# A change to a kernel

A Trainium2 kernel in raw Bass. Each change is traced through the code before it is run; then its result is given, and at the end why.

## The inputs

From the reference program:

~~~python
D_MODEL = 1024
BATCH = 1
SEQ = 256
DEPTH = 2
CHUNK = 64
BLOCK = 128
N_META = 16
PAD_FRONT = BLOCK - N_META
HEAD_DIM = 64
SB_WIDTH = D_MODEL // 2
SB_HEADS = SB_WIDTH // HEAD_DIM
RWKV_WIDTH = D_MODEL // 2
RWKV_HEADS = RWKV_WIDTH // HEAD_DIM
DECAY_RANK = max(32, round(1.8 * D_MODEL ** 0.5 / 32) * 32)
AAA_RANK = max(32, round(1.8 * D_MODEL ** 0.5 / 32) * 32)
MV_RANK = max(32, round(1.3 * D_MODEL ** 0.5 / 32) * 32)
GATE_RANK = max(32, round(0.6 * D_MODEL ** 0.8 / 32) * 32)
RWKV_COLS = 3 * RWKV_WIDTH + DECAY_RANK + AAA_RANK + GATE_RANK
RWKV_SPLITS = (RWKV_WIDTH, RWKV_WIDTH + DECAY_RANK, 2 * RWKV_WIDTH + DECAY_RANK,
               3 * RWKV_WIDTH + DECAY_RANK, 3 * RWKV_WIDTH + DECAY_RANK + AAA_RANK)
RWKV_GN_EPS = 64e-5
SWA_Q_HEADS = 8
SWA_KV_HEADS = 2
SWA_GROUPS = SWA_Q_HEADS // SWA_KV_HEADS
SWA_WIDTH = SWA_Q_HEADS * HEAD_DIM
SWA_KV_WIDTH = SWA_KV_HEADS * HEAD_DIM
WINDOW = 128
WINDOW_CHUNKS = WINDOW // CHUNK
N_BRANCH = 3
~~~

The reference program's inputs, by name, type and shape:

~~~text
x: float32 [1, 256, 1024]
meta_tokens: float32 [16, 1024]
rel_bias: float32 [32, 8]
norm_mix: float32 [2, 1024]
w_in: float32 [2, 1024, 7200]
tshift_mu: float32 [2, 1824]
rwkv_w0: float32 [2, 512]
rwkv_w2: float32 [2, 64, 512]
rwkv_a0: float32 [2, 512]
rwkv_a2: float32 [2, 64, 512]
rwkv_g2: float32 [2, 160, 512]
rwkv_k_k: float32 [2, 512]
rwkv_k_a: float32 [2, 512]
rwkv_r_k: float32 [2, 8, 64]
rwkv_ln_g: float32 [2, 512]
rwkv_ln_b: float32 [2, 512]
vres_mu: float32 [1, 1024]
vres_w1: float32 [1, 1024, 32]
vres_w2: float32 [1, 32, 512]
vres_b: float32 [1, 512]
sinks: float32 [2, 8]
w_proj_a: float32 [2, 512, 1024]
w_proj_b: float32 [2, 512, 1024]
w_proj_c: float32 [2, 512, 1024]
w_out: float32 [2, 1024, 1024]
norm_ffn: float32 [2, 1024]
dense_w_gate: float32 [1, 1024, 3584]
dense_w_up: float32 [1, 1024, 3584]
dense_w_down: float32 [1, 3584, 1024]
moe_router: float32 [1, 1024, 8]
moe_w_gate: float32 [1, 8, 1024, 3584]
moe_w_up: float32 [1, 8, 1024, 3584]
moe_w_down: float32 [1, 8, 3584, 1024]
norm_final: float32 [1024]
~~~

## The kernel

This version passes the check below. Parts that the changes do not touch are left out, as marked.

~~~python
from contextlib import ExitStack
import numpy as np
import concourse.bass as bass
from concourse import mybir
F32 = mybir.dt.float32
F32R = mybir.dt.float32r
I32 = mybir.dt.int32
U32 = mybir.dt.uint32
ALU = mybir.AluOpType
ACT = mybir.ActivationFunctionType
AX = mybir.AxisListType
P = 128
D = 1024
KT = D // P
SEQ, META = 256, 16
T = SEQ + META
DEPTH = 2
HD = 64
HALF = D // 2
NP_ = HALF // P
CH = 64
PADC = 48
TP = T + PADC
NCH = TP // CH
NXC = SEQ // CH
FF = 3584
FG = FF // 512
NE = 8
SLOTS = 128
PASSES = -(-SEQ // SLOTS)
N_IN = 7200
COL_R, COL_W, COL_K, COL_V, COL_A, COL_G = 1536, 2048, 2112, 2624, 3136, 3200
COL_CQ, COL_CK, COL_GATE = 3360, 3872, 4128
NBUCKET = 32
LINE = 336
LINE_TOP = T - 1
RING = 3
DENSE_BLOCKS = (range(0, 4), range(4, FG))
EPS = 1e-6
GN_EPS = 64e-5
DECAY_SCALE = -float(np.exp(-0.5))
QS = HD ** -0.5
CONST_COLS = {}
_at = 0
for _n, _w in (("ident", P), ("ones", P), ("headones", P), ("negsuffix", P), ("negones", P), ("negmask", P),
               ("before", P), ("sbmask", 432), ("level", 6 * CH), ("turned", CH), ("causal", 2 * CH),
               ("stack", CH), ("reset", TP), ("iota", 2 * P), ("iota8", NE), ("bucket", LINE)):
    CONST_COLS[_n] = (_at, _w)
    _at += _w
NCONST = _at
PARAM_COLS = {}
# ... lines 52 to 58 left out
NPARAM = _at
PER_LAYER = dict(
# ... lines 61 to 65 left out
MOE_ORDER = []
for _f in range(FG):
    MOE_ORDER += [("g", _f), ("u", _f)]
    if _f:
        MOE_ORDER.append(("d", _f - 1))
MOE_ORDER.append(("d", FG - 1))
def weight_chunks():
    out = []
    for l in range(DEPTH):
        for name, c0, n in (("Aq", 0, 512), ("Ak", 512, 512), ("Av", 1024, 512), ("Cq", COL_CQ, 512), ("Ckv", COL_CK, 256),
                            ("Br", COL_R, 512), ("Bk", COL_K, 512), ("Bv", COL_V, 512), ("Bx", COL_W, 288)):
            out.append((l, name, n))
        for h in range(2):
            out.append((l, f"E{h}", 512))
        for b in range(3):
            for h in range(2 if b else 0):
                out.append((l, f"G{b}{h}", 512))
            out.append((l, f"P{b}", 512))
        for h in range(2):
            out.append((l, f"O{h}", 512))
        if l == 0:
            for block in DENSE_BLOCKS:
                for f in block:
                    out += [(l, f"DG{f}", 512), (l, f"DU{f}", 512)]
                for f in block:
                    out.append((l, f"DD{f}", 512))
    return out
CHUNKS = weight_chunks()
CHUNK_AT = {}
# ... lines 95 to 98 left out
NWEIGHT = _at
def build_trunk(nc, x, meta, weights, experts, router, w2, a2, g2, vw1, vw2, rel_bias, consts, params, out):
# ... lines 101 to 112 left out
    BASE = halves
    line = nc.dram_tensor("bias_line", (NE, CH, LINE), F32, kind="Internal").ap()
    with ExitStack() as ctx:
        def sb(name, shape, dt=F32):
            return ctx.enter_context(nc.sbuf_tensor(name, shape, dt))
        sems = {}
        def S(name):
            if name not in sems:
                sems[name] = ctx.enter_context(nc.semaphore(name))
            return sems[name]
        def at(name, l, i):
            assert 0 <= i < PER_LAYER[name], name
            return l * PER_LAYER[name] + i + 1
# ... lines 126 to 135 left out
        vw2_sb = sb("vw2_sb", [32, HALF])
        router_sb = sb("router_sb", [P, KT, NE])
        relb = sb("relb", [NBUCKET, NE])
        lin = sb("lin", [NE, LINE])
        bias0 = sb("bias0", [P, 4, 80])
        biasb = sb("biasb", [P, 4, P])
# ... lines 142 to 147 left out
        VF = sb("VF", [P, NP_, TP])
# ... lines 149 to 151 left out
        def pinned(name, shape, offset):
            return nc.alloc_sbuf_tensor_at(name, shape, F32R, offset=offset)
# ... lines 154 to 157 left out
        WH = [pinned(f"WH{i}", [P, 2048], at1 + 4 * 2048 * 2 * i) for i in range(3)]
        WL = [pinned(f"WL{i}", [P, 2048], at1 + 4 * 2048 * (2 * i + 1)) for i in range(3)]
        XGH, XGL = [pinned(nm, [P, D], at2 + 4 * o) for nm, o in (("XGH", 8448), ("XGL", 9472))]
        HTH, HTL = [[pinned(f"{nm}{i}", [P, 512], at2 + 4 * (o + 512 * i)) for i in range(2)] for nm, o in (("HTH", 10496), ("HTL", 11520))]
        XL = pinned("XL", [P, KT, T + 1], at_xn)
        YL = [pinned("YL0", [P, NP_, T], at_ya), pinned("YL1", [P, NP_, TP], at2), pinned("YL2", [P, NP_, T], at_yc)]
        ML, XH = pinned("ML", [P, KT, T], at2 + 4 * 4 * TP), pinned("XH", [P, KT, T], at2 + 4 * (4 * TP + 2 * KT * T + 4 * T))
        YH = [pinned(f"YH{b}", [P, NP_, T], at2 + 4 * (4 * TP + 3 * KT * T + 4 * T + b * NP_ * T)) for b in range(3)]
        FXH = pinned("FXH", [P, KT, T], at2)
        FHH, FHL = [pinned(nm, [P, 16, T], at2 + 4 * (KT * T + i * 16 * T)) for i, nm in enumerate(("FHH", "FHL"))]
        PS = ctx.enter_context(nc.psum_tensor("PS", [P, 8, 512], F32))
        def C(name, lo=0, n=None):
            o, w = CONST_COLS[name]
            return cst[:, o + lo:o + (w if n is None else lo + n)]
        def prm_col(l, name, i):
            o, w = PARAM_COLS[name]
            return prm[:, l, o + i:o + i + 1]
        def carve(area, specs):
            got, o = [], 0
            for shape in specs:
# ... lines 178 to 181 left out
                if len(shape) == 3:
                    v = v.rearrange("p (a b c) -> p a b c", b=shape[1], c=shape[2])
                got.append(v)
                o += n
            assert o <= area.shape[1], (o, area.shape)
            return got
        (xin,) = carve(area1, [(3, D)])
        qA, kA, vA, uA, spA, atA, qCm, qCx, kC, vC = carve(
            area1, [(8, T), (4, 384), (3, 512), (2, 432), (2, 432), (2, 432), (4, META), (NXC, 4, CH), (T,), (T,)])
        vW, sC, mC, pTC, pTm = carve(area1, [(4, P), (4, 144), (32,), (4, P), (4, P)])
        def chunk_set(i):
            return carve(area1[:, i * 11 * 256:(i + 1) * 11 * 256], [(4, 2, CH), (4, 2, CH), (2, 4, CH), (2, 4, CH), (4, CH), (4, CH), (4, CH)])
        BA, HA, NV, BHT, TI, TT, XW = zip(*[chunk_set(i) for i in range(2)])
        Xst, Ust, state0, state1 = carve(area1[:, 2 * 11 * 256:], [(4, CH)] * 4)
        states = state0, state1
        EG = area1[:, area1.shape[1] - KT * T:].rearrange("p (a b) -> p a b", b=T)
        assert area1.shape[1] - KT * T >= 26 * 256
        R, KK, DD, K, V, LW, G, AI, GT = carve(area2, [(4, TP)] * 9)
        RK = area2[:, 0:2 * 4 * TP].rearrange("p (x a t) -> p x a t", x=2, t=TP)
        (PX,) = carve(area2[:, 9 * 4 * TP:], [(3, TP)])
        Y, BN = LW, G
        (_, MG, SG, TMP) = carve(area2, [(4, TP), (KT, T), (KT, T), (4, T)])
        (_, _, HF, SF) = carve(area2, [(KT, T), (16, T), (16, T), (4, T)])
        (SQ,) = carve(area2, [(KT, T)])
        LWG, SV = G, KK
        SQ_v = area2[:, 4 * TP:4 * TP + KT * T].rearrange("p (a b) -> p a b", b=T)
        (_, hnT, MS, MH, SEL, SELT, YE, MR) = carve(
            area2, [(KT, T), (2, D), (512,), (512,), (4, SLOTS), (SEQ,), (D,), (192,)])
        ostage = area2[:, 0:2 * D].rearrange("p (a n) -> p a n", a=2)
        LAST = (3, 5, 5, 5, 5)
        def earlier(l, c, per_chunk):
            return l * sum(per_chunk(q) for q in range(NCH)) + sum(per_chunk(q) for q in range(c))
        def nth(l, c):
            return earlier(l, c, lambda q: 1) + 1
        def nth_level(l, c, w):
            return earlier(l, c, lambda q: LAST[q]) + w
        def nth_rows(l, c, w):
            return earlier(l, c, lambda q: LAST[q] - 1) + w
        N_TILES = 15
        N_UNITS = (5, 4)
        def unit_tiles(l, u):
            lo, hi = N_TILES * u // N_UNITS[l], N_TILES * (u + 1) // N_UNITS[l]
            return range(lo, lo + 2), range(lo + 2, hi)
        n_linked = {}
        def link(eng, ins, name):
            n_linked[name] = n_linked.get(name, 0) + 1
            ins.then_inc(S(name), 1)
            eng.wait_ge(S(name), n_linked[name])
        ENGINES = ("pe", "act", "dve")
        stage_no = dict.fromkeys(ENGINES, 0)
        def end_stage(eng, who):
            stage_no[who] += 1
            eng.drain().then_inc(S(f"{who}_stage"), 1)
            for other in ENGINES:
                if other != who:
                    eng.wait_ge(S(f"{other}_stage"), stage_no[who])
        def bc(v, shape, axis):
            return v.unsqueeze(axis).broadcast_to(shape)
        N_SETUP = 9
        block = ctx.enter_context(nc.Block())
        landed_at = []
        total = [0] * RING
        for i in range(len(chunks)):
            total[i % RING] += 32
            landed_at.append(total[i % RING])
        landed_moe0 = list(total)
        assert len(MOE_ORDER) % RING == 0
        PER_BUF = len(MOE_ORDER) // RING
        HALVES = 2 * len(MOE_ORDER)
        assert HALVES % 3 == 0
        first_half = {key: 2 * i for i, key in enumerate(MOE_ORDER)}
        def used(n, kind, f, half=1):
            return n * HALVES + (first_half[(kind, f)] + half + 1 + BASE)
        half_chunk = [name for name in split_half for _ in range(2)]
        def after_half(events, l, name, half):
            return events.setdefault(split_half[(l, name)] + half + 2, [])
        def split_stage(work, first, count, events, done=0):
            for g in range(first, first + count + 2):
                if first + done <= g < first + count:
                    work(g)
                for do, *args in events.get(g, []):
                    do(*args)
        def at_half(events, kind, f, half, later):
            events.setdefault(min(first_half[(kind, f)] + half + later, HALVES - 1), [])
            return events[min(first_half[(kind, f)] + half + later, HALVES - 1)]
        def expert_loads(sp, e, n, run, last):
            for i in range(len(MOE_ORDER)):
                b = (MOE0 + i) % RING
                sp.wait_ge(S("w_lo"), n * HALVES + (2 * i - 2 * RING + 2 + BASE))
                for half in range(2):
                    sp.dma_start(ring[b][:, 2048 * half:2048 * half + 2048], experts[e, 2 * i + half, :, :]).then_inc(S(f"landed{b}"), 16)
        def for_all_experts(eng, body, before=None):
            if before:
                before(eng, 0)
            with eng.Fori(0, NE - 1) as e:
                body(eng, e, e, 0, False)
            body(eng, NE - 1, NE - 1, 0, True)
            with overflow_branch(eng):
                with eng.Fori(0, PASSES - 1) as again:
                    if before:
                        before(eng, again + 1)
                    with eng.Fori(0, NE - 1) as e:
                        body(eng, e, again * NE + e + NE, again + 1, False)
                    body(eng, NE - 1, again * NE + (2 * NE - 1), again + 1, True)
        def overflow_branch(eng):
            eng.wait_ge(S("route_flag"), 1)
            flag = eng.value_load(small[0:1, 40:41].bitcast(I32), min_val=0, max_val=1)
            return eng.If(flag > 0)
        @block.sync
        def _(sp):
            def bias_tables():
                sp.wait_ge(S("lin_copied"), 1)
                sp.dma_start(line, bc(lin[:, :], [NE, CH, LINE], 1)).then_inc(S("line_stored"), 16)
                sp.wait_ge(S("line_stored"), 16)
                def toeplitz(dst, head0, r0, rows, unit_step, units, n):
                    src = bass.AP(tensor=line.tensor, offset=head0 * CH * LINE + r0,
                                  ap=[[LINE - 1, rows], [unit_step * CH * LINE, units], [1, n]])
                    sp.dma_start(dst, src).then_inc(S("bias_ready"), 16)
                for j2 in range(2):
                    rows = slice(64 * j2, 64 * j2 + 64)
                    toeplitz(bias0[rows, :, :], j2, LINE_TOP - META, 64, 2, 4, 80)
                    toeplitz(biasb[rows, :, :], j2, LINE_TOP - 64, 64, 2, 4, P)
                    for c in range(1, NXC):
                        toeplitz(biasm[rows, c - 1, :, :], j2, LINE_TOP - META - 64 * c, 64, 2, 4, META)
                for j in range(4):
                    toeplitz(biasq[16 * j:16 * j + 16, :, :], j, LINE_TOP, META, 4, 2, META)
            sp.wait_ge(S("setup_x"), 64)
            for i, (l, name, width) in enumerate(chunks):
# ... lines 310 to 328 left out
        def _(pe):
            def chunk(l, name):
                i = position[(l, name)]
                pe.wait_ge(S(f"landed{i % RING}"), landed_at[i])
                return ring[i % RING]
            def release(ins):
                ins.then_inc(S("chunk_used"), 1)
            def k8(buf, n=512):
                return buf[:, 0:8 * n].rearrange("p (k n) -> p k n", k=8)
            def three_products(o, lh, ll, rh, rl, first, last):
                pe.matmul(o, lh, rh, start=first, stop=False, skip_group_check=True)
                pe.matmul(o, ll, rh, start=False, stop=False, skip_group_check=True)
                return pe.matmul(o, lh, rl, start=False, stop=last, skip_group_check=True)
            def half_ready(g):
                pe.wait_ge(S("w_lo"), g + 1)
                return WH[g % 3], WL[g % 3]
# ... lines 345 to 366 left out
            def spare():
                return pe.drain()
            def norm(l, which):
                pe.wait_ge(S("sq_done"), at("sq_done", l, which) if l < DEPTH else 2 * DEPTH + 1)
                for k in range(KT):
                    ins = pe.matmul(PS[:, 0, 0:T], C("ones"), SQ[:, k, :], start=(k == 0), stop=(k == KT - 1))
                ins.then_inc(S("sum_done"), 1)
# ... lines 374 to 394 left out
            for l in range(DEPTH):
# ... lines 396 to 406 left out
                if l == 0:
                    pe.wait_ge(S("setup"), 16 * N_SETUP)
                    pe.wait_ge(S("proj_copied"), at("proj_copied", l, 7))
                    pe.matmul(PS[0:NE, 7, 0:LINE], relb[:, :], C("bucket")[0:NBUCKET, :], start=True, stop=True).then_inc(S("line_done"), 1)
                end_stage(pe, "pe")
                def zscores(h):
# ... lines 413 to 588 left out
                def both(bank, col, lhs, rhs, n=CH, first=None, start=True):
                    for p in range(4):
                        for r in heads:
                            ins = pe.matmul(PS[r, bank, n * p + col:n * p + col + n], lhs[r, p], rhs(r, p),
                                            start=start if first is None else first and p == 0, stop=True, skip_group_check=True)
                    return ins
                def columns(c):
                    return slice(c * CH, (c + 1) * CH)
                def products_b(c):
                    s_, cc = c % 2, columns(c)
                    if c >= 2:
                        pe.wait_ge(S("r_yc"), nth(l, c - 2))
                    both(2 + s_, 0, KK[:, :, cc], lambda r, p: AI[r, p, cc])
                    both(2 + s_, 256, V[:, :, cc], lambda r, p: C("stack")[r, :]).then_inc(S("r_n"), 1)
                    both(0, 0, AI[:, :, cc], lambda r, p: RK[r, :, p, cc], 2 * CH).then_inc(S("r_b"), 1)
                def products_h(c):
                    cc = columns(c)
                    if c >= 2:
                        pe.wait_ge(S("r_state"), earlier(l, c - 2, lambda q: q < NCH - 1) + 1)
                    both(1, 0, K[:, :, cc], lambda r, p: RK[r, :, p, cc], 2 * CH).then_inc(S("r_h"), 1)
                def turn_rows(c):
                    cc = columns(c)
                    pe.wait_ge(S("r_bc"), nth(l, c))
                    both(0, 0, AI[:, :, cc], lambda r, p: C("stack")[r, :])
                    both(0, 256, K[:, :, cc], lambda r, p: C("stack")[r, :]).then_inc(S("r_t"), 1)
                def level_product(c, w):
                    s_ = c % 2
                    if w == 1:
                        pe.wait_ge(S("r_open_t"), nth(l, c))
                    else:
                        pe.wait_ge(S("r_ti"), nth_rows(l, c, w - 1))
                    both(2 + s_, 0, BA[s_][:, :, 1, :], lambda r, p: TI[s_][r, p, :]).then_inc(S("r_p"), 1)
# ... lines 621 to 637 left out
                def solve(c):
                    s_ = c % 2
                    pe.wait_ge(S("r_rc"), nth(l, c))
                    pe.wait_ge(S("r_tt"), nth_level(l, c, LAST[c]))
                    if c + 1 < NCH:
                        pe.wait_ge(S("r_tc"), nth(l, c + 1))
                    both(0, 0, TT[s_], lambda r, p: Xst[r, p, :]).then_inc(S("r_u"), 1)
                def state_step(c):
                    s_ = c % 2
                    pe.wait_ge(S("r_uc"), nth(l, c))
                    if c < NCH - 1:
                        both(1, 0, BHT[s_][:, 0], lambda r, p: Ust[r, p, :], first=True)
                        both(1, 0, BHT[s_][:, 1], lambda r, p: NV[s_][r, 1, p, :], first=False).then_inc(S("r_s"), 1)
                def outputs(c):
                    s_, cc = c % 2, columns(c)
                    if c:
                        both(0, 0, states[c % 2], lambda r, p: R[r, p, cc], first=True)
                    both(0, 0, NV[s_][:, 1], lambda r, p: HA[s_][r, p, 0, :], first=c == 0)
                    pe.wait_ge(S("r_bm"), nth(l, c))
                    both(0, 0, Ust, lambda r, p: BA[s_][r, p, 0, :], first=False).then_inc(S("r_y"), 1)
# ... lines 658 to 702 left out
                            def before():
                                if b == 1 and h == 0:
                                    pe.wait_ge(S("x_lo"), 7 * l + half + 2)
                                if half == 0:
                                    pe.wait_ge(S("m_read"), at("m_read", l, 2 * (b - 1) + h))
# ... lines 708 to 711 left out
                        def before(d_):
                            if b and half == 0 and d_ % 4 == 0:
                                pe.wait_ge(S("m_s"), at("m_s", l, 2 * b + d_ // 4))
# ... lines 715 to 718 left out
                        def before():
                            if h == 0:
                                pe.wait_ge(S("x_lo"), 7 * l + 6 + half)
# ... lines 722 to 759 left out
            pe.wait_ge(S("q_sel"), 1)
            sel = lambda t: MR[:, 16 + 8 * t:24 + 8 * t]
            pe.matmul(PS[:, 5, 0:8], C("before"), sel(0), start=True, stop=True)
            pe.matmul(PS[:, 5, 8:16], C("ones"), sel(0), start=True, stop=False, skip_group_check=True)
# ... lines 764 to 767 left out
            def gather(wait_for):
                pe.wait_ge(S("e_sel"), wait_for)
                for k in range(KT):
                    for t in range(2):
                        ins = pe.matmul(PS[:, 2 + k // 4, (k % 4) * SLOTS:(k % 4 + 1) * SLOTS], hnT[:, t, k * P:(k + 1) * P],
                                        SEL[:, t, :], start=(t == 0), stop=(t == 1))
                ins.then_inc(S("e_xg"), 1)
            def turn_hidden(n, f):
                pe.wait_ge(S("e_h"), n * FG + (f + 1))
                for q in range(4):
                    ins = pe.transpose(PS[:, 6, q * P:(q + 1) * P], MH[:, q * P:(q + 1) * P], C("ident"))
                ins.then_inc(S("e_ht"), 1)
            def half_products(n, j):
                kind, f = MOE_ORDER[j // 2]
                half, s_ = j % 2, (BASE + j) % 3
                if (kind, f, half) == ("g", 1, 0):
                    pe.wait_ge(S("e_free"), n + 1)
                pe.wait_ge(S("w_lo"), n * HALVES + (j + 1 + BASE))
                if kind in "gu":
                    o = PS[:, 2 * (f % 2) + (kind == "u"), :]
                    for i in range(4):
                        k = 4 * half + i
                        x_, w_ = slice(k * SLOTS, (k + 1) * SLOTS), slice(i * 512, (i + 1) * 512)
                        ins = three_products(o, XGH[:, x_], XGL[:, x_], WH[s_][:, w_], WL[s_][:, w_], k == 0, k == KT - 1)
                else:
# ... lines 793 to 800 left out
                ins.then_inc(S("w_used"), 1)
            def expert_products(pe, e, n, run, last):
                for j in range(1, HALVES):
                    kind, f = MOE_ORDER[j // 2]
                    half = j % 2
# ... lines 806 to 808 left out
                    if (kind, f, half) == ("u", 3, 1):
                        pe.wait_ge(S("e_selg"), n + 1)
                        for t in range(2):
                            ins = pe.transpose(PS[:, 7, t * P:(t + 1) * P], SEL[:, 2 + t, :], C("ident"))
                        ins.then_inc(S("e_st"), 1)
                    if (kind, f, half) == ("d", FG - 2, 0):
                        turn_hidden(n, FG - 1)
                        gather(n + run + 2)
                pe.wait_ge(S("e_xgl"), n + run + 2)
                if not last:
                    half_products(n + 1, 0)
# ... lines 820 to 825 left out
                ins.then_inc(S("e_sc"), 1)
            def first_gather(pe, run):
                gather(run * (NE + 1) + 1)
                pe.wait_ge(S("e_xgl"), run * (NE + 1) + 1)
                half_products(run * NE, 0)
            for_all_experts(pe, expert_products, first_gather)
            end_stage(pe, "pe")
# ... lines 833 to 841 left out
        def _(act):
            def a(ins):
                link(act, ins, "act_chain")
            n_dma = [0]
            def load(dst, src):
                act.dma_start(dst, src).then_inc(S("setup"), 16)
                n_dma[0] += 1
# ... lines 849 to 855 left out
            def low_rank(l, ld):
                ld(wwa[0:64, :], w2[l])
                ld(wwa[64:P, :], a2[l])
                ld(wg0[:, :], g2[l, 0:P, :])
                ld(wg1[:, :], g2[l, P:P + 32, :])
# ... lines 861 to 878 left out
            def norm(l, which, fill=()):
                act.activation(SQ[:, :, :], hT[:, :, :], ACT.Square).then_inc(S("sq_done"), 1)
                for g in fill[:1]:
                    high_half(g)
                act.wait_ge(S("ms_done"), 2 * l + which + 1)
                act.activation(rstd[:, :], rstd[:, :], ACT.Sqrt).then_inc(S("rt_done"), 1)
                for g in fill[1:]:
                    high_half(g)
# ... lines 887 to 897 left out
            for l in range(DEPTH):
# ... lines 899 to 905 left out
                if l == 0:
                    act.wait_ge(S("setup"), 16 * N_SETUP)
                    act.wait_ge(S("line_done"), 1)
                    act.activation(lin[:, :], PS[0:NE, 7, 0:LINE], ACT.Copy).then_inc(S("lin_copied"), 1)
                end_stage(act, "act")
                def soft(h):
# ... lines 912 to 1005 left out
                def rows4(bank, lo=0):
                    return PS[:, bank, lo:lo + 256].rearrange("p (a b) -> p a b", a=4)
                def copied_b(c):
                    s_ = c % 2
                    act.wait_ge(S("r_n"), nth(l, c))
                    act.activation(NV[s_][:, :, :, :].rearrange("p x a b -> p (x a b)"), PS[:, 2 + s_, :], ACT.Copy).then_inc(S("r_nc"), 1)
                    act.wait_ge(S("r_b"), nth(l, c))
                    act.activation(BA[s_][:, :, :, :].rearrange("p a x b -> p (a x b)"), PS[:, 0, :], ACT.Copy).then_inc(S("r_bc"), 1)
                def copied_h(c):
                    s_ = c % 2
                    act.wait_ge(S("r_h"), nth(l, c))
                    act.activation(HA[s_][:, :, :, :].rearrange("p a x b -> p (a x b)"), PS[:, 1, :], ACT.Copy).then_inc(S("r_hc"), 1)
                def copied_rows(c):
                    s_ = c % 2
                    act.wait_ge(S("r_t"), nth(l, c))
                    act.activation(BHT[s_][:, :, :, :].rearrange("p x a b -> p (x a b)"), PS[:, 0, :], ACT.Copy).then_inc(S("r_tc"), 1)
# ... lines 1022 to 1028 left out
                def copied_right(c):
                    act.wait_ge(S("r_r"), nth(l, c))
                    act.activation(Xst[:, :, :], rows4(1), ACT.Copy, scale=-1.0).then_inc(S("r_rc"), 1)
                def copied_solution(c):
                    act.wait_ge(S("r_u"), nth(l, c))
                    act.activation(Ust[:, :, :], rows4(0), ACT.Copy).then_inc(S("r_uc"), 1)
                def copied_output(c):
                    act.wait_ge(S("r_y"), nth(l, c))
                    act.activation(Y[:, :, c * CH:(c + 1) * CH], rows4(0), ACT.Copy).then_inc(S("r_yc"), 1)
# ... lines 1038 to 1074 left out
                for b, y in ((1, R[:, :, PADC:TP]), (2, yC[:, :, :])):
                    act.activation(YH[b][:, :, :], y, ACT.Copy).then_inc(S("x_hi"), 1)
                def gates(b, h):
                    act.wait_ge(S("w_used"), split_half[(l, f"G{b}{h}")] + 2)
                    if b:
                        act.wait_ge(S("m_read"), at("m_read", l, 2 * (b - 1) + h))
                    act.activation(SG[:, 4 * h:4 * h + 4, :], PS[:, 4 * h:4 * h + 4, 0:T], ACT.Sigmoid).then_inc(S("m_s"), 1)
                def merged_high(h):
                    act.wait_ge(S("m_sum"), 2 * l + h + 1)
                    act.activation(XH[:, 4 * h:4 * h + 4, :], MG[:, 4 * h:4 * h + 4, :], ACT.Copy).then_inc(S("x_hi"), 1)
                events = {}
                for b in range(1, 3):
                    for h in range(2):
                        after_half(events, l, f"G{b}{h}", 1).append((gates, b, h))
                for h in range(2):
                    after_half(events, l, "P2", 1).append((merged_high, h))
                split_stage(high_half, first_split[l], 18, events, 3)
                if l == 0:
                    low_rank(1, lambda d_, s_: act.dma_start(d_, s_).then_inc(S("low_rank1"), 16))
                    act.wait_ge(S("low_rank1"), 64)
                end_stage(act, "act")
                norm(l, 1, [first_split["dense"] + i for i in range(3)] if l == 0 else ())
                end_stage(act, "act")
                if l == 0:
                    act.activation(FXH[:, 0:4, :], xn[:, 0:4, 1:T + 1], ACT.Copy).then_inc(S("fx_hi"), 1)
                    act.activation(FXH[:, 4:8, :], xn[:, 4:8, 1:T + 1], ACT.Copy).then_inc(S("fx_hi"), 1)
                    def silu(f):
                        act.wait_ge(S("w_used"), split_half[(0, f"DG{f}")] + 2)
                        if f:
                            act.wait_ge(S("f_h"), f)
                        act.activation(SF[:, :, :], PS[:, 0:4, 0:T], ACT.Silu).then_inc(S("f_s"), 1)
                    def hidden_high(f):
                        q = 4 * (f % 4)
                        act.wait_ge(S("f_h"), f + 1)
                        act.activation(FHH[:, q:q + 4, :], HF[:, q:q + 4, :], ACT.Copy).then_inc(S("f_hi"), 1)
                    events = {}
                    for f in range(FG):
                        after_half(events, l, f"DG{f}", 1).append((silu, f))
                        after_half(events, l, f"DU{f}", 1).append((hidden_high, f))
                    split_stage(high_half, first_split["dense"], 6 * FG, events, 3)
                    end_stage(act, "act")
            act.wait_ge(S("q_turn"), 1)
            for t in range(2):
                ins = act.activation(hnT[:, t, :].rearrange("p (a b) -> p a b", a=2), PS[:, 1 + 2 * t:3 + 2 * t, :], ACT.Copy)
            a(ins)
            act.wait_ge(S("q_gap"), 1)
            act.activation(MR[:, 176:178], MR[:, 176:178], ACT.Exp).then_inc(S("q_exp"), 1)
            end_stage(act, "act")
            def expert_high(n, j):
                b = (MOE0 + j // 2) % RING
                if j % 2 == 0:
                    act.wait_ge(S(f"landed{b}"), n * (32 * PER_BUF) + (landed_moe0[b] + 32 * (j // 2 // RING + 1)))
                act.wait_ge(S("w_used"), n * HALVES + (j - 2 + BASE))
                act.activation(WH[(BASE + j) % 3][:, :], ring[b][:, 2048 * (j % 2):2048 * (j % 2) + 2048], ACT.Copy).then_inc(S("w_hi"), 1)
            def gathered_high(act, wait_for):
                act.wait_ge(S("e_xg"), wait_for)
                act.activation(XGH[:, :].rearrange("p (a b) -> p a b", a=2), PS[:, 2:4, :], ACT.Copy).then_inc(S("e_xgh"), 1)
            def expert_highs(act, e, n, run, last):
                def gate(f):
                    act.wait_ge(S("w_used"), used(n, "g", f))
                    act.activation(MS[:, :], PS[:, 2 * (f % 2), :], ACT.Silu).then_inc(S("e_s"), 1)
                def hidden_high(f):
                    act.wait_ge(S("e_ht"), n * FG + (f + 1))
                    act.activation(HTH[f % 2][:, :], PS[:, 6, :], ACT.Copy).then_inc(S("e_hth"), 1)
                def scatter_rows(f):
                    act.wait_ge(S("e_st"), n + 1)
                    act.activation(SELT[:, :], PS[:, 7, 0:SEQ], ACT.Copy).then_inc(S("e_stc"), 1)
                events = {}
                for f in range(FG):
                    at_half(events, "g", f, 1, 2).append((gate, f))
                    at_half(events, "u", f, 1, 5 if f < FG - 1 else 3).append((hidden_high, f))
                at_half(events, "u", 3, 1, 4).append((scatter_rows, 3))
                for j in range(3, HALVES):
                    expert_high(n, j)
                    for do, f in events.get(j, []):
                        do(f)
                gathered_high(act, n + run + 2)
                if not last:
                    expert_high(n + 1, 0)
                    expert_high(n + 1, 1)
                act.wait_ge(S("w_used"), used(n, "d", FG - 1))
                act.activation(YE[:, :].rearrange("p (a b) -> p a b", a=2), PS[:, 4:6, :], ACT.Copy).then_inc(S("e_y"), 1)
                if not last:
                    expert_high(n + 1, 2)
            def first_highs(act, run):
                for j in range(3):
                    expert_high(run * NE, j)
                gathered_high(act, run * (NE + 1) + 1)
            for_all_experts(act, expert_highs, first_highs)
            end_stage(act, "act")
            norm(DEPTH, 0)
            for t in range(4):
                act.wait_ge(S("out_turned"), t + 1)
                act.activation(ostage[:, t // 2, 512 * (t % 2):512 * (t % 2) + 512], PS[:, 1 + t, :], ACT.Copy).then_inc(S("out_copied"), 1)
        @block.gpsimd
        def _(pool):
            for l in range(DEPTH):
                for c in range(NCH):
                    s_ = c % 2
                    pool.wait_ge(S("r_bc"), nth(l, c))
                    pool.tensor_tensor(BA[s_][:, :, 0, :], BA[s_][:, :, 0, :], bc(C("causal", 0, CH), [P, 4, CH], 1), ALU.mult)\
                        .then_inc(S("r_bm"), 1)
                    pool.wait_ge(S("r_hc"), nth(l, c))
                    pool.tensor_tensor(HA[s_][:, :, :, :], HA[s_][:, :, :, :],
                                       bc(C("causal").rearrange("p (x b) -> p x b", x=2), [P, 4, 2, CH], 1), ALU.mult).then_inc(S("r_hm"), 1)
        @block.vector
        def _(dve):
            def v(ins):
                link(dve, ins, "dve_chain")
            tt = lambda o, a_, b_, op: dve.tensor_tensor(o, a_, b_, op)
            dve.memset(xn[:, :, 0:1], 0.0)
            v(dve.memset(egc[:, :, :], 0.0))
            end_stage(dve, "dve")
            def low_half(g):
                dve.wait_ge(S("w_hi"), g + 1)
                tt(WL[g % 3][:, :], ring[position[half_chunk[g]] % RING][:, 2048 * (g % 2):2048 * (g % 2) + 2048],
                   WH[g % 3][:, :].bitcast(F32), ALU.subtract).then_inc(S("w_lo"), 1)
            def norm(l, which, gain):
                dve.wait_ge(S("sum_done"), 2 * l + which + 1)
                dve.tensor_scalar(rstd[:, :], PS[:, 0, 0:T], 1.0 / D, EPS, ALU.mult, ALU.add).then_inc(S("ms_done"), 1)
                dve.wait_ge(S("rt_done"), 2 * l + which + 1)
                v(dve.reciprocal(rstd[:, :], rstd[:, :]))
                for k in range(KT):
                    ins = dve.scalar_tensor_tensor(xn[:, k, 1:T + 1], hT[:, k, :], prm_col(min(l, DEPTH - 1), gain, k), rstd[:, :],
                                                   ALU.mult, ALU.mult)
                return ins
            for l in range(DEPTH):
                dve.memset(kA[:, :, T:384], 0.0)
                dve.memset(qA[:, :, :], 0.0)
                dve.memset(vA[:, 2, :], 0.0)
                if l == 0:
                    dve.wait_ge(S("setup_p"), 16)
                v(norm(l, 0, "norm_mix"))
                end_stage(dve, "dve")
                end_stage(dve, "dve")
                for h in range(8):
                    s, b = h % 2, 2 * (h % 2)
                    dve.wait_ge(S("u_done"), 8 * l + h + 1)
                    if h >= 2:
                        dve.wait_ge(S("arg_done"), at("arg_done", l, h - 2))
                    dve.scalar_tensor_tensor(spA[:, s, 0:T], PS[:, b, 0:T], 0.0, uA[:, s, 0:T], ALU.max, ALU.add)
                    v(dve.scalar_tensor_tensor(spA[:, s, T:432], PS[:, b + 1, 0:160], 0.0, uA[:, s, T:432], ALU.max, ALU.add))
                    tt(spA[:, s, :], spA[:, s, :], C("sbmask"), ALU.mult).then_inc(S("sp_done"), 1)
                    if h % 2 == 1:
                        p = h // 2
                        dve.wait_ge(S("ya_done"), at("ya_done", l, p))
                        dve.tensor_copy(yA[:, p, :], PS[:, 4 + p % 2, 0:T]).then_inc(S("ya_copied"), 1)
                end_stage(dve, "dve")
                if l == 0:
                    dve.wait_ge(S("bias_ready"), 16 * 14)
# ... lines 1225 to 1282 left out
                TR = slice(PADC, TP)
# ... lines 1284 to 1343 left out
                def new_state(c):
                    dve.wait_ge(S("r_s"), earlier(l, c, lambda q: q < NCH - 1) + 1)
                    old, new = states[c % 2], states[(c + 1) % 2]
                    v(tt(new[:, :, :], old[:, :, :], rows4(1), ALU.add))
                    tt(new[:, :, :], new[:, :, :], bc(egc[:, :, c], [P, 4, CH], 2), ALU.mult).then_inc(S("r_state"), 1)
# ... lines 1349 to 1374 left out
                def operand_low(n, lo, x_, hi):
                    dve.wait_ge(S("x_hi"), 7 * l + n)
                    tt(lo, x_, hi.bitcast(F32), ALU.subtract).then_inc(S("x_lo"), 1)
# ... lines 1378 to 1399 left out
                def merged_low(h):
                    q = slice(4 * h, 4 * h + 4)
                    dve.wait_ge(S("x_hi"), 7 * l + 6 + h)
                    tt(ML[:, q, :], MG[:, q, :], XH[:, q, :].bitcast(F32), ALU.subtract).then_inc(S("x_lo"), 1)
                def residual(h):
                    q = slice(4 * h, 4 * h + 4)
                    dve.wait_ge(S("w_used"), split_half[(l, f"O{h}")] + 2)
                    v(tt(hT[:, q, :], hT[:, q, :], PS[:, q, 0:T], ALU.add))
                events = {}
                for b in range(3):
                    for h in range(2):
                        after_half(events, l, f"P{b}", 1).append((gated, b, h))
                        if b == 2:
                            after_half(events, l, f"P{b}", 1).append((merged_low, h))
                for h in range(2):
                    after_half(events, l, f"O{h}", 1).append((residual, h))
                split_stage(low_half, first_split[l], 18, events, 3)
                end_stage(dve, "dve")
                v(norm(l, 1, "norm_ffn"))
                end_stage(dve, "dve")
                if l == 0:
# ... lines 1421 to 1424 left out
                    def hidden(f):
                        dve.wait_ge(S("w_used"), split_half[(0, f"DU{f}")] + 2)
                        dve.wait_ge(S("f_s"), f + 1)
                        q = 4 * (f % 4)
                        tt(HF[:, q:q + 4, :], SF[:, :, :], PS[:, 4:8, 0:T], ALU.mult).then_inc(S("f_h"), 1)
                    def hidden_low(f):
                        q = 4 * (f % 4)
                        dve.wait_ge(S("f_hi"), f + 1)
                        tt(FHL[:, q:q + 4, :], HF[:, q:q + 4, :], FHH[:, q:q + 4, :].bitcast(F32), ALU.subtract).then_inc(S("f_lo"), 1)
                    def down(last, h):
                        q = slice(4 * h, 4 * h + 4)
                        dve.wait_ge(S("w_used"), split_half[(0, f"DD{last}")] + 2)
                        tt(hT[:, q, :], hT[:, q, :], PS[:, q, 0:T], ALU.add).then_inc(S("f_acc"), 1)
                    events = {}
                    for f in range(FG):
                        after_half(events, l, f"DU{f}", 1).append((hidden, f))
                        after_half(events, l, f"DU{f}", 1).append((hidden_low, f))
                    for block in DENSE_BLOCKS:
                        for h in range(2):
                            after_half(events, l, f"DD{block[-1]}", 1).append((down, block[-1], h))
                    split_stage(low_half, first_split["dense"], 6 * FG, events)
                    end_stage(dve, "dve")
            dve.wait_ge(S("q_log"), 1)
            idx = MR[:, 96:112].bitcast(U32)
            v(dve.tensor_copy(MR[:, 0:16], PS[:, 0, 0:16]))
            for t in range(2):
                v(dve.max(MR[:, 112 + 8 * t:120 + 8 * t], MR[:, 8 * t:8 * t + 8]))
                v(dve.max_index(idx[:, 8 * t:8 * t + 8], MR[:, 112 + 8 * t:120 + 8 * t], MR[:, 8 * t:8 * t + 8]))
            v(dve.tensor_copy(MR[:, 128:144], idx))
            for t in range(2):
                v(tt(MR[:, 176 + t:177 + t], MR[:, 113 + 8 * t:114 + 8 * t], MR[:, 112 + 8 * t:113 + 8 * t], ALU.subtract))
            dve.memset(small[:, 63:64], 0.0).then_inc(S("q_gap"), 1)
            dve.wait_ge(S("q_exp"), 1)
            v(dve.tensor_scalar(MR[:, 178:180], MR[:, 176:178], 1.0, None, ALU.add))
            v(dve.reciprocal(MR[:, 178:180], MR[:, 178:180]))
            v(tt(MR[:, 180:182], MR[:, 176:178], MR[:, 178:180], ALU.mult))
            for t in range(2):
                sel, gate = MR[:, 16 + 8 * t:24 + 8 * t], MR[:, 32 + 8 * t:40 + 8 * t]
                one, two = MR[:, 48:56], MR[:, 56:64]
                v(dve.tensor_scalar(one, C("iota8"), MR[:, 128 + 8 * t:129 + 8 * t], None, ALU.is_equal))
                v(dve.tensor_scalar(two, C("iota8"), MR[:, 129 + 8 * t:130 + 8 * t], None, ALU.is_equal))
                v(tt(sel, one, two, ALU.add))
                v(dve.tensor_scalar(one, one, MR[:, 178 + t:179 + t], None, ALU.mult))
                v(dve.scalar_tensor_tensor(gate, two, MR[:, 180 + t:181 + t], one, ALU.mult, ALU.add))
            dve.memset(small[:, 63:64], 0.0).then_inc(S("q_sel"), 1)
            dve.wait_ge(S("q_rank"), 1)
            v(dve.memset(MR[:, 64:82], -1.0))
            for t in range(2):
                slot = MR[:, 64 + 9 * t:72 + 9 * t]
                v(dve.scalar_tensor_tensor(slot, PS[:, 5, 8 * t:8 * t + 8], 1.0, MR[:, 16 + 8 * t:24 + 8 * t], ALU.add, ALU.mult))
                v(dve.tensor_scalar(slot, slot, -1.0, None, ALU.add))
            v(dve.tensor_reduce(small[:, 41:42], PS[:, 5, 16:24], AX.X, ALU.max))
            dve.tensor_scalar(small[:, 40:41].bitcast(I32), small[:, 41:42], float(SLOTS), None, ALU.is_gt).then_inc(S("route_flag"), 1)
            dve.wait_ge(S("route_flag"), 1)
            end_stage(dve, "dve")
            slots = MR[:, 64:64 + 2 * (NE + 1)].rearrange("p (t e) -> p t e", t=2)
            gates = MR[:, 32:48].rearrange("p (t e) -> p t e", t=2)
            def v_e(wait_for, ins):
                ins.then_inc(S("e_chain"), 1)
                dve.wait_ge(S("e_chain"), wait_for)
            def expert_low(n, j):
                half = j % 2
                dve.wait_ge(S("w_hi"), n * HALVES + (j + 1 + BASE))
                tt(WL[(BASE + j) % 3][:, :], ring[(MOE0 + j // 2) % RING][:, 2048 * half:2048 * half + 2048],
                   WH[(BASE + j) % 3][:, :].bitcast(F32), ALU.subtract).then_inc(S("w_lo"), 1)
            def expert_hidden(dve, e, n, run, last):
                steps = 4
                def link_e(i, ins):
                    v_e(n * steps + (i + 1), ins)
                dve.memset(small[:, 59:60], 0.0).then_inc(S("e_free"), 1)
                link_e(0, dve.tensor_copy(MR[:, 164:166], gates[:, :, bass.ds(e, 1)]))
                link_e(1, dve.tensor_copy(MR[:, 160:162], slots[:, :, bass.ds(e, 1)]))
                for t in range(2):
                    ins = dve.tensor_scalar(SEL[:, 2 + t, :], C("iota", 0, SLOTS), MR[:, 160 + t:161 + t], MR[:, 164 + t:165 + t],
                                            ALU.is_equal, ALU.mult)
                ins.then_inc(S("e_selg"), 1)
                link_e(2, dve.tensor_copy(MR[:, 162:164], slots[:, :, bass.ds(e + 1, 1)]))
                dve.wait_ge(S("e_xg"), n + run + 1)
                select_next(S("e_sel"))
                def hidden(f):
                    dve.wait_ge(S("w_used"), used(n, "u", f))
                    dve.wait_ge(S("e_s"), n * FG + (f + 1))
                    tt(MH[:, :], MS[:, :], PS[:, 2 * (f % 2) + 1, :], ALU.mult).then_inc(S("e_h"), 1)
                def hidden_low(f):
                    dve.wait_ge(S("e_hth"), n * FG + (f + 1))
                    tt(HTL[f % 2][:, :], PS[:, 6, :], HTH[f % 2][:, :].bitcast(F32), ALU.subtract).then_inc(S("e_htl"), 1)
                events = {}
                for f in range(FG):
                    at_half(events, "u", f, 1, 2).append((hidden, f))
                    at_half(events, "u", f, 1, 5 if f < FG - 1 else 3).append((hidden_low, f))
                for j in range(3, HALVES):
                    expert_low(n, j)
                    for do, f in events.get(j, []):
                        do(f)
                gathered_low(n + run + 2)
                if not last:
                    for j in range(3):
                        expert_low(n + 1, j)
                dve.wait_ge(S("e_sc"), n + 1)
                halves = lambda x_: x_.rearrange("p (a b) n -> p a b n", b=2)
                for i, b in enumerate((2, 6)):
                    o = halves(hT[:, 4 * i:4 * i + 4, META:T])
                    ins = tt(o, o, PS[:, b:b + 2, :].rearrange("p a (b n) -> p a b n", b=2), ALU.add)
                link_e(3, ins)
            def gathered_low(wait_for):
                dve.wait_ge(S("e_xgh"), wait_for)
                tt(XGL[:, :].rearrange("p (a b) -> p a b", a=2), PS[:, 2:4, :], XGH[:, :].bitcast(F32).rearrange("p (a b) -> p a b", a=2),
                   ALU.subtract).then_inc(S("e_xgl"), 1)
            def select_next(sem):
                for t in range(2):
                    ins = dve.tensor_scalar(SEL[:, t, :], C("iota", 0, SLOTS), MR[:, 162 + t:163 + t], None, ALU.is_equal)
                ins.then_inc(sem, 1)
            def first_select(dve, run):
                if not (isinstance(run, int) and run == 0):
                    ins = dve.tensor_scalar(slots, slots, -float(SLOTS), None, ALU.add)
                    ins.then_inc(S("p_chain"), 1)
                    dve.wait_ge(S("p_chain"), run * 2)
                dve.tensor_copy(MR[:, 162:164], slots[:, :, 0]).then_inc(S("p_chain"), 1)
                dve.wait_ge(S("p_chain"), run * 2 + 1)
                select_next(S("e_sel"))
                for j in range(3):
                    expert_low(run * NE, j)
                gathered_low(run * (NE + 1) + 1)
            for_all_experts(dve, expert_hidden, first_select)
            end_stage(dve, "dve")
            norm(DEPTH, 0, "norm_final").then_inc(S("fin"), 1)
    return nc
def constant_array():
    c = np.zeros((P, NCONST), np.float32)
    def put(name, v):
        o, w = CONST_COLS[name]
        assert v.shape[1] == w
        c[:v.shape[0], o:o + w] = v
    i = np.arange(P)
    row, col = i[:, None], i[None, :]
    head = (row // HD) == (col // HD)
    put("ident", row == col)
    put("ones", np.ones((P, P)))
    put("headones", head)
    put("negsuffix", -1.0 * (row >= col))
    put("negones", -np.ones((P, P)))
    put("negmask", -1e30 * (row >= col))
    put("before", row < col)
    sb = np.ones((P, 432))
    sb[:, 0:P] = row < col
    sb[:, T:T + P] = row < col
    sb[:, 416:432] = (row < col)[:, 0:16]
    put("sbmask", sb)
    rs, cs = row % CH, np.arange(CH)[None, :]
    level = []
    for v in range(6):
        b = 1 << v
        level.append(-1.0 * ((rs // (2 * b) == cs // (2 * b)) & (rs // b % 2 == 1) & (cs // b % 2 == 0)))
    put("level", np.concatenate(level, 1))
    put("turned", -1.0 * ((rs // 2 == cs // 2) & (rs % 2 == 0) & (cs % 2 == 1)))
    put("causal", np.concatenate([rs <= cs, rs < cs], 1))
    put("stack", (row % CH) == np.arange(CH)[None, :])
    put("reset", np.tile((np.arange(TP) % CH != 0)[None], (P, 1)))
    put("iota", np.tile(np.arange(2 * P)[None], (P, 1)))
    put("iota8", np.tile(np.arange(NE)[None], (P, 1)))
    n = np.maximum(LINE_TOP - np.arange(LINE), 0)
    large = 16 + (np.log(np.maximum(n, 1).astype(np.float32) / np.float32(16)) / np.float32(np.log(8.0)) * np.float32(16)).astype(np.int32)
    bucket = np.where(n < 16, n, np.minimum(large, NBUCKET - 1))
    put("bucket", np.arange(NBUCKET)[:, None] == bucket[None])
    return c
def parameter_array(a):
    out = np.zeros((DEPTH, P, NPARAM), np.float32)
    for l in range(DEPTH):
        def put(name, v):
            o, w = PARAM_COLS[name]
            out[l, :v.shape[0], o:o + w] = v
        tiles = lambda v: np.asarray(v).reshape(-1, P).T
        mu = np.asarray(a["tshift_mu"][l])
        b = COL_R
        put("norm_mix", tiles(a["norm_mix"][l]))
        put("norm_ffn", tiles(a["norm_ffn"][l]))
        put("mu_r", tiles(mu[0:512]))
        put("mu_k", tiles(mu[COL_K - b:COL_K - b + 512]))
        put("mu_v", tiles(mu[COL_V - b:COL_V - b + 512]))
        put("mu_wa", np.concatenate([mu[COL_W - b:COL_W - b + 64], mu[COL_A - b:COL_A - b + 64]])[:, None])
        put("mu_g0", mu[COL_G - b:COL_G - b + P][:, None])
        put("mu_g1", mu[COL_G - b + P:COL_G - b + P + 32][:, None])
        for n, k in (("w0", "rwkv_w0"), ("a0", "rwkv_a0"), ("k_k", "rwkv_k_k"), ("k_a", "rwkv_k_a"), ("r_k", "rwkv_r_k"),
                     ("ln_g", "rwkv_ln_g"), ("ln_b", "rwkv_ln_b")):
            put(n, tiles(np.asarray(a[k][l]).reshape(-1)))
# ... lines 1610 to 1646 left out
def expert_array(a):
    gate, up = [a[n][0].reshape(NE, 2, 4, P, FG, 512).transpose(0, 4, 1, 3, 2, 5).reshape(NE, FG, 2, P, 2048)
                for n in ("moe_w_gate", "moe_w_up")]
    down = a["moe_w_down"][0].reshape(NE, FG, 2, 2, P, D).transpose(0, 1, 2, 4, 3, 5).reshape(NE, FG, 2, P, 2048)
    out = np.empty((NE, len(MOE_ORDER), 2, P, 2048), np.float32)
    for i, (kind, f) in enumerate(MOE_ORDER):
        out[:, i] = {"g": gate, "u": up, "d": down}[kind][:, f]
    return out.reshape(NE, 2 * len(MOE_ORDER), P, 2048)
_PLAIN = ["x", "meta_tokens"]
_PLAIN_SMALL = ["moe_router", "rwkv_w2", "rwkv_a2", "rwkv_g2", "vres_w1", "vres_w2", "rel_bias"]
def kernel(**inputs):
# ... lines 1658 to 1666 left out
    for name, a in given:
        arrays[f"in_{name}"] = a
        args.append(nc.dram_tensor(f"in_{name}", a.shape, mybir.dt.from_np(a.dtype), kind="ExternalInput").ap())
    args.append(nc.dram_tensor("out_0", (1, SEQ, D), F32, kind="ExternalOutput").ap())
# ... lines 1671 to 1674 left out
~~~

## The check

Each version is built for the chip and then run in the instruction-level simulator with its race detector on. The run must end, and the outputs must be finite and agree with the reference within bounds. A version can fail by a data race, a semaphore race, a deadlock, NaN or inf, wrong values, a read of memory that it has not written, or a refusal by the build. The simulator fills memory that was never written with NaN and refuses most reads of bytes that still belong to an earlier tile.

## Change 1, to the kernel above

~~~diff
--- before.py
+++ after.py
@@ -245,6 +245,7 @@
             total[i % RING] += 32
             landed_at.append(total[i % RING])
         landed_moe0 = list(total)
+        AHEAD = 4
         assert len(MOE_ORDER) % RING == 0
         PER_BUF = len(MOE_ORDER) // RING
         HALVES = 2 * len(MOE_ORDER)
@@ -1145,7 +1146,8 @@
                     at_half(events, "u", f, 1, 5 if f < FG - 1 else 3).append((hidden_high, f))
                 at_half(events, "u", 3, 1, 4).append((scatter_rows, 3))
                 for j in range(3, HALVES):
-                    expert_high(n, j)
+                    if j >= AHEAD:
+                        expert_high(n, j)
                     for do, f in events.get(j, []):
                         do(f)
                 gathered_high(act, n + run + 2)
@@ -1155,11 +1157,14 @@
                 act.wait_ge(S("w_used"), used(n, "d", FG - 1))
                 act.activation(YE[:, :].rearrange("p (a b) -> p a b", a=2), PS[:, 4:6, :], ACT.Copy).then_inc(S("e_y"), 1)
                 if not last:
-                    expert_high(n + 1, 2)
+                    for j in range(2, AHEAD):
+                        expert_high(n + 1, j)
             def first_highs(act, run):
                 for j in range(3):
                     expert_high(run * NE, j)
                 gathered_high(act, run * (NE + 1) + 1)
+                for j in range(3, AHEAD):
+                    expert_high(run * NE, j)
             for_all_experts(act, expert_highs, first_highs)
             end_stage(act, "act")
             norm(DEPTH, 0)
@@ -1492,15 +1497,17 @@
                 def link_e(i, ins):
                     v_e(n * steps + (i + 1), ins)
                 dve.memset(small[:, 59:60], 0.0).then_inc(S("e_free"), 1)
-                link_e(0, dve.tensor_copy(MR[:, 164:166], gates[:, :, bass.ds(e, 1)]))
-                link_e(1, dve.tensor_copy(MR[:, 160:162], slots[:, :, bass.ds(e, 1)]))
-                for t in range(2):
-                    ins = dve.tensor_scalar(SEL[:, 2 + t, :], C("iota", 0, SLOTS), MR[:, 160 + t:161 + t], MR[:, 164 + t:165 + t],
-                                            ALU.is_equal, ALU.mult)
-                ins.then_inc(S("e_selg"), 1)
-                link_e(2, dve.tensor_copy(MR[:, 162:164], slots[:, :, bass.ds(e + 1, 1)]))
-                dve.wait_ge(S("e_xg"), n + run + 1)
-                select_next(S("e_sel"))
+                def select_rows(f):
+                    link_e(0, dve.tensor_copy(MR[:, 164:166], gates[:, :, bass.ds(e, 1)]))
+                    link_e(1, dve.tensor_copy(MR[:, 160:162], slots[:, :, bass.ds(e, 1)]))
+                    for t in range(2):
+                        ins = dve.tensor_scalar(SEL[:, 2 + t, :], C("iota", 0, SLOTS), MR[:, 160 + t:161 + t], MR[:, 164 + t:165 + t],
+                                                ALU.is_equal, ALU.mult)
+                    ins.then_inc(S("e_selg"), 1)
+                def select_tokens(f):
+                    link_e(2, dve.tensor_copy(MR[:, 162:164], slots[:, :, bass.ds(e + 1, 1)]))
+                    dve.wait_ge(S("e_xg"), n + run + 1)
+                    select_next(S("e_sel"))
                 def hidden(f):
                     dve.wait_ge(S("w_used"), used(n, "u", f))
                     dve.wait_ge(S("e_s"), n * FG + (f + 1))
@@ -1512,13 +1519,16 @@
                 for f in range(FG):
                     at_half(events, "u", f, 1, 2).append((hidden, f))
                     at_half(events, "u", f, 1, 5 if f < FG - 1 else 3).append((hidden_low, f))
+                at_half(events, "g", 2, 0, 0).append((select_rows, 2))
+                at_half(events, "g", 4, 0, 0).append((select_tokens, 4))
                 for j in range(3, HALVES):
-                    expert_low(n, j)
+                    if j >= AHEAD:
+                        expert_low(n, j)
                     for do, f in events.get(j, []):
                         do(f)
                 gathered_low(n + run + 2)
                 if not last:
-                    for j in range(3):
+                    for j in range(AHEAD):
                         expert_low(n + 1, j)
                 dve.wait_ge(S("e_sc"), n + 1)
                 halves = lambda x_: x_.rearrange("p (a b) n -> p a b n", b=2)
@@ -1545,6 +1555,8 @@
                 for j in range(3):
                     expert_low(run * NE, j)
                 gathered_low(run * (NE + 1) + 1)
+                for j in range(3, AHEAD):
+                    expert_low(run * NE, j)
             for_all_experts(dve, expert_hidden, first_select)
             end_stage(dve, "dve")
             norm(DEPTH, 0, "norm_final").then_inc(S("fin"), 1)
~~~

### Trace

1. Hunks, in diff order.
- Shared constants: `AHEAD = 4` is added; nothing else changes there.
- ACT body: `expert_high(n, j)` is skipped for j = 3.
- ACT tail: after the YE copy, `expert_high(n + 1, j)` runs for j = 2, 3. It touches WH, `w_hi` and the `w_used` wait.
- ACT `first_highs`: half 3 is added after `gathered_high`.
- DVE body start: the selections move into `select_rows` (MR 164:166, MR 160:162, SEL 2:4, `e_selg`, chain 0 and 1) and `select_tokens` (MR 162:164, SEL 0:2, chain 2, `e_xg` wait, `e_sel`).
- DVE events: these run at (g,2,0) and (g,4,0). Half 3 is skipped in the loop, and lows 0..3 of n+1 run at the tail.
- DVE `first_select`: low 3 is added after `gathered_low`.

2. Numbering of halves. FG = 7, so MOE_ORDER is g0,u0,g1,u1,d0,g2,u2,d1,g3,u3,d2,g4,u4,d3,g5,u5,d4,g6,u6,d5,d6: 21 entries, HALVES = 42. First halves: g0 0, u0 2, g1 4, u1 6, d0 8, g2 10, u3 18, g4 22, u6 36, d5 38, d6 40. `select_rows` therefore lands at j = 10 and `select_tokens` at j = 22. Hidden events fall at 5, 9, 15, 21, 27, 33, 39 and low events at 8, 12, 18, 24, 30, 36, 40. Both new indices lie inside range(3, 42), so each event runs once per expert. The tuples are `(do, f)`, and both new functions take one argument.

3. Is each half converted exactly once and in order? For n = 0, `first_highs` gives 0,1,2,3 and the body gives 4..41. Its tail gives 0,1 of expert 1, then YE, then 2,3. Expert 3, a middle trip, starts its body at 4 with 0..3 made by expert 2. Expert 7 gets 0..3 from expert 6 and makes none, as `if not last` guards both places. An overflow pass starts with `first_highs` at n = 8·(pass), again 0..3. `w_hi` thus counts 42 per expert in order. DVE gives the same sequence for `w_lo`: `range(AHEAD)` at the tail, 0..2 plus 3 at the start of a pass, 4..41 in the body. Absolute counts such as n*42 + j+1+BASE stay true.

4. Could the early half 3 overwrite WH while half 0 is in use? They share slot BASE%3. `act.wait_ge(S("w_used"), n * HALVES + (j - 2 + BASE))` becomes (n+1)*42+1+BASE, the completion of half 0 of expert n+1. PE's half 0 itself waited for w_lo of (n+1)*42+1+BASE, so DVE's read of that WH slot is over too. DVE low 3 waits for w_hi at (n+1)*42+4+BASE, raised after ACT's wait, so WL's old contents have been consumed. Both slots are safe.

5. Has ring data for half 3 landed? The landed wait exists only for even j. Half 3 belongs to chunk 1, whose wait is made at j = 2, just before it on ACT in both places. At the start of a pass j = 2 is in the first loop, before half 3. The value 32*(0+1) above the base covers both 16-count DMAs of the chunk, so no intermediate DMA value is used; the Trainium skill warns that only the full count means landed data. SP reloads the slot only on a later w_lo count, and w_lo of half 3 implies its w_hi. The ring is covered.

6. Is there a cycle at the tail? ACT order: gathered_high, high 0, high 1, wait d6, YE (`e_y`), high 2, high 3. DVE order: gathered_low (`e_xgl`), lows 0..3, wait `e_sc`. PE order: wait `e_xgl`, half 0 of n+1, then omitted lines 820-825 ending in `e_sc`. High 3 needs PE half 0, which needs `e_xgl` and low 0. Low 0 needs high 0, already issued ahead on ACT. DVE low 3 needs high 3 only. The printed PE code places half 0 before the `e_sc` section, and that section's input from ACT, `e_y`, precedes high 3. No edge returns.

7. Does the start of a pass cycle? ACT: highs 0..2, gathered_high, high 3. DVE: select, lows 0..2, gathered_low, low 3. PE: gather, wait `e_xgl`, half 0. Had half 3 stood before the gathered copies it would wait on a PE that waits on them; the added loops stand after them. For pass 1, the threshold is 8*42+1+BASE, reached by that same half 0. It progresses.

8. The chain counter. `link_e` uses n*4+1..4 on `e_chain`. Order is now link 0,1 at j = 10, link 2 at j = 22, link 3 at the end. No other printed increment uses `e_chain`, and the DVE functions run between these do not use it. For n = 0 values are 1,2,3,4; for n = 7, 29..32. Every pointer-scalar read of MR still follows a semaphore wait on its copy. The Trainium skill says that the drain does not make a same-engine read-after-write safe, and here the wait is kept: link 1 for MR 160:162, link 0 for MR 164:166, link 2 for MR 162:164.

9. What did the earlier `e_xg` wait protect once moved? It preceded all lows and hidden events in the body. Its value n+run+1 is already implied at body entry: the previous tail's `gathered_low` waited for `e_xgh` n+run+1, which ACT raises after `e_xg` n+run+1. At the start of a pass the same holds with run*9+1. Its removal from the front exposes no buffer, and it still precedes the SEL 0:2 write.

10. SEL 2:4. Reader: PE transposes at (u,3,1), j = 19, after `e_selg` n+1. The writer at j = 10 of expert n must follow the transposes of n-1; DVE waited for `e_sc` n before leaving n-1, and PE raised it after its j loop. Could PE block DVE before j = 10? DVE low 10 needs high 10, which needs w_used through half 7; none needs `e_selg`. PE at 19 then finds it.

11. SEL 0:2. Reader: gather at d5 half 0, j = 38, after `e_sel` n+run+2. Increments: 1 at the start, one per expert at j = 22, so n = 0 gives 2, n = 7 gives 9, and pass 1 starts at 10 = 9+1. DVE's low 22 needs w_used through half 19; the `e_selg` of the transposes was given at j = 10. Column e+1 = 8 for expert 7 is inside the nine-column slots, filled by the -1 memset.

12. PSUM. `e_free` still follows link 3 of the preceding residual, before PE writes bank 2 at j = 4. The bank 7 transposes at j = 19 come after that wait, so the later selection does not loosen them. ACT's `scatter_rows` at j = 23 waits for `e_st`. The new half 3 conversions touch only SBUF. Operands keep their shapes and engines, so legality is unchanged. Lines 793-800, 806-808 and 820-825 are left out; no verdict is taken from them.

13. Weighing: the counts, slots and waits match on first, middle, last and overflow trips. The riskiest new access is ACT's write of WH slot BASE%3 for half 3 of the next expert, closed by the `w_used` wait at (n+1)*42+1+BASE, with PE's half 0 issued ahead of the scatter. The forecast is a pass.

Verdict before the run: it passes the check (chance of passing: 94 in 100).

### Result

The version passed the check. It also gave the right result on a Trainium2 chip.

## Why change 1 passed

A near version deadlocked:

~~~text
DeadlockException: Deadlock detected!
simulate(): machine quiescent with 15 timeline(s) still parked — deadlock:
  Core 0: DVE waits for ACT, ACT waits for PE, PE waits for DVE.
  The program has branches, so an instruction said to be still to come may never run.
  Core 0: DVE is stuck at I-14853 (TensorTensor, kernel.py:1188): e_s (Sem227) is 0 and must be >= 1. ACT I-12688 (Activation, kernel.py:1136) would add 1, but ACT is stuck at it; 23 more instructions would add to it.
[cut]
~~~

From that version to this one:

~~~diff
--- before.py
+++ after.py
@@ -1146,6 +1146,7 @@
                     at_half(events, "u", f, 1, 5 if f < FG - 1 else 3).append((hidden_high, f))
                 at_half(events, "u", 3, 1, 4).append((scatter_rows, 3))
-                for j in range(AHEAD, HALVES):
-                    expert_high(n, j)
+                for j in range(3, HALVES):
+                    if j >= AHEAD:
+                        expert_high(n, j)
                     for do, f in events.get(j, []):
                         do(f)
@@ -1521,6 +1522,7 @@
                 at_half(events, "g", 2, 0, 0).append((select_rows, 2))
                 at_half(events, "g", 4, 0, 0).append((select_tokens, 4))
-                for j in range(AHEAD, HALVES):
-                    expert_low(n, j)
+                for j in range(3, HALVES):
+                    if j >= AHEAD:
+                        expert_low(n, j)
                     for do, f in events.get(j, []):
                         do(f)
~~~

The easiest place to break was the event keyed to half 3. `at_half(events, "g", f, 1, 2)` puts `gate` for f = 0 at 0 + 1 + 2 = 3, exactly the half whose conversion moved ahead. ACT keeps `for j in range(3, HALVES)` and guards only `expert_high(n, j)` with `if j >= AHEAD`, so gate 0 still runs and raises `e_s` once for each f.

In the near version, ACT's `range(AHEAD, HALVES)` began at 4 and dropped that gate. DVE's `hidden` for f = 0 runs at j = 5 and waits for `e_s` at n * FG + 1. The message shows that stop: `e_s` "is 0 and must be >= 1". The ACT gate still to come is one plus "23 more", 24 in all. That is four copies of the body with six gates each; seven would give 28.

That ACT gate, likely f = 1, waits for PE, and PE for DVE. The message does not name PE's wait. It is likely `e_h` in `turn_hidden`, whose call for f = 0 is left out.

The rule comes from the code: a loop that also dispatches events must visit every event index. DVE has no event at 3, so its altered loop bound dropped nothing.

The new WH write for half 3 is held by the `w_used` wait for half 0.

The trace in hindsight. The forecast was right. Steps 3 to 7 decided it by counting halves and ordering the tail, and their printed counts recompute. The real risk was not closed. Step 2 lists DVE's events and the two new ones but never ACT's `gate` at j = 3. Step 10 follows DVE to j = 10 without the `e_s` wait of `hidden` at 5 and 9. Both are omissions; Step 6 took the position of the `e_y` wait from left-out PE lines. The pass settles that doubt for the simulated run, and the chip run agrees.

To carry over. When a conversion is moved out of a loop that also dispatches events by index, list every event keyed to the removed index on each engine, and check that the loop still visits it.
